# A change to a kernel

A Trainium2 kernel in raw Bass. Each change is traced through the code before it is run; then its result is given, and at the end why.

## The inputs

From the reference program:

~~~python
D_MODEL = 1024
BATCH = 1
SEQ = 512
DEPTH = 2
N_A = DEPTH // 2
N_B = DEPTH - N_A
POOL_WINDOWS = (2, 4, 8, 16)
N_POOL_GROUPS = len(POOL_WINDOWS)
GROUP_CH = D_MODEL // N_POOL_GROUPS
HEAD_DIM = 64
N_Q_HEADS = D_MODEL // HEAD_DIM
N_KV_HEADS = 4
Q_PER_KV = N_Q_HEADS // N_KV_HEADS
WINDOW = 128
BLOCK = 128
ROPE_THETA = 10000.0
ATTN_SCALE = 1.0 / math.sqrt(HEAD_DIM)
NEG_INF = -1e30
D_FF = 2816
CONV_WIDTH = 3
RMS_EPS = 1e-6
N_MIXERS = 2
N_A_LAYERS = (DEPTH + 1) // 2
N_B_LAYERS = DEPTH // 2
NORM_EPS = 1e-5
D_FF_2 = 4 * D_MODEL
N_MOD = 6
S5_WIDTH = D_MODEL
S5_GROUP = 16
S5_GROUPS = S5_WIDTH // S5_GROUP
S5_STATE = 64
S5_CHUNK = 128
S5_DT_MIN = 0.001
S5_DT_MAX = 0.1
M2_D_INNER = 2 * D_MODEL
M2_HEADDIM = 64
M2_HEADS = M2_D_INNER // M2_HEADDIM
M2_GROUPS = 4
M2_HPG = M2_HEADS // M2_GROUPS
M2_STATE = 128
M2_CONV = 4
M2_CHUNK = 128
M2_CONV_DIM = M2_D_INNER + 2 * M2_GROUPS * M2_STATE
M2_IN_DIM = M2_D_INNER + M2_CONV_DIM + M2_HEADS
M2_DT_MIN = 0.001
def setup_inputs(seed=0):
    out = dict(first_inputs(seed))
    for name, value in second_inputs(seed + 1).items():
        if name != "x":
            out[name + "_2"] = value
    return out
def setup_inputs(seed=0):
    import zlib
    import numpy as np
    out = dict(_drawn_inputs(seed))
    spreads = {}
    factors = {'ffn_conv_b': 3.481,
     'norm_mix_g_2': 5.718,
     'norm_mlp_g_2': 3.869,
     's5_lambda_re_2': 64.0,
     's5_lambda_im_2': 64.0,
     's5_log_dt_2': 64.0,
     's5_b_re_2': 64.0,
     's5_b_im_2': 64.0,
     's5_c_re_2': 64.0,
     's5_c_im_2': 64.0,
     's5_b_glu_2': 8.0,
     'm2_conv_b_2': 43.194,
     'm2_d_2': 52.16,
     'm2_norm_g_2': 25.917}
    for name, (base, spread) in spreads.items():
        noise = np.random.default_rng([zlib.crc32(name.encode()), seed]).standard_normal(out[name].shape)
        drawn = base * np.exp(spread * noise) if base else spread * noise
        out[name] = jnp.asarray(drawn.astype(out[name].dtype))
    for name, factor in factors.items():
        out[name] = (out[name] * factor).astype(out[name].dtype)
    return out
~~~

## The kernel

This version passes the check below. Parts that the changes do not touch are left out, as marked.

~~~python
from contextlib import ExitStack, contextmanager
import numpy as np
import concourse.bass as bass
from concourse import mybir
P = 128
T = 512
D = 1024
DC = D // P
FF = 2816
FC = FF // P
FH = FC // 2
MC = 4 * D // P
MH = MC // 2
DI = 2 * D
# ... lines 15 to 17 left out
NB = T // P
TILE = 16 * P
HALF = FH * P
EPS_A, EPS_B = 1e-6, 1e-5
# ... lines 22 to 71 left out
           "coef_re": (15, 0, 2, 4, 6), "coef_im": (16, 1, 3, 5, 7)}
M2_STEP = {name: k + 1 for names in (
    ("dt_copied", "a_exp", "dt_exp", "dt_ln", "acs_hi_done", "rows_copied", "cdec_done"),
    ("dt_abs", "dt_onep", "acs_done", "acs_split", "decay_arg"), ("rows_t", "alast_done")) for k, name in enumerate(names)}
START = {"mod_kept": 1, "xbc_done": 3}
POOL_SET = {name: k + 1 for k, name in enumerate(("ones", "planes", "s5", "rows180", "rows181"))}
def eight(name, n=8):
# ... lines 79 to 87 stand in the diff
    table, n = [], 0
    for pieces in [(8, 2), (8, 8, 8), (8, 2)] + [(8, 2)] * 4:
        for p in pieces:
            n += p
            table.append(n)
    return table[:-1] + [n - 1]
ADDS = norm_adds_table()
# ... lines 95 to 98 left out
    def after(self, k=1):
# ... lines 100 to 116 left out
def build(nc, weights, ada, c_row, vecs, consts, x_in, x_rows, pos_in, s5_b, s5_c, out):
# ... lines 118 to 136 left out
    tg, tv, gl = place("tg", 2 * T), place("tv", 2 * T), place("gl", 2 * T)
    sq, sqsum, rstd = place("sq", 2 * T), place("sqsum", T), place("rstd", T)
    vec, mod = place("vec", NV), place("mod", 2 * ADA)
    gain, rcol = place("gain", DC), place("rcol", NB)
    mod_at = place("mod_at", 2)
    ident, perm, ones = place("ident", P), place("perm", P), place("ones", P)
# ... lines 143 to 145 left out
    ada_w, cond = place("ada_w", TILE, offset=A0 + 56 * KB), place("cond", D, offset=A0 + 24 * KB)
    x_tok = place("x_tok", NB * D, offset=A0)
# ... lines 148 to 166 left out
    b_c, c_c = place("s5_b", D, offset=A0 + 12 * KB), place("s5_c", D, offset=A0 + 16 * KB)
    plane5 = [[place(f"plane{u}{k}", D, offset=A0 + (32 + 8 * u + 4 * k) * KB) for k in range(2)] for u in range(2)]
    prod5 = [place("prod5", D, offset=A0), place("prod5_next", D, offset=A0 + 56 * KB)]
    cross5 = [place("cross5", D, offset=A0 + 8 * KB), place("cross5_next", D, offset=A0 + 60 * KB)]
# ... lines 171 to 173 left out
    b_again = place("b_again", D, offset=A0 + 28 * KB)
    bt_re = place("bt_re", D, offset=S0 + 16 * KB)
    bt_im = [place("bt_im0", T, offset=A0 + 22 * KB), place("bt_im1", T, offset=A0 + 54 * KB)]
    table5 = [place("table5", D, offset=A0 + 24 * KB), gl, tg, tv]
    par5 = [place(f"par5{k}", PAR5, offset=A0 + 9 * k * KB) for k in range(4)]
    tab5 = [place(f"tab5{k}", D, offset=A0 + (36 + 4 * k) * KB) for k in range(3)]
# ... lines 180 to 183 left out
    decay5 = [sqsum, rstd]
    PLANES5 = 10
    par_dram = nc.dram_tensor("par5_dram", (DC * P, PAR5), f32, kind="Internal").ap()
    tab_dram = nc.dram_tensor("tab5_dram", (DC * P, D), f32, kind="Internal").ap()
# ... lines 188 to 227 left out
    ps = nc.psum_tensor("ps", [P, 8 * T], f32).__enter__()
    def bank(b, cols=T, p0=0, p1=P, off=0):
        return ps[p0:p1, b * T + off:b * T + off + cols]
    NORM, SUMS = 4, 6
    TH = T // 2
    KV_SUMS = 7
# ... lines 234 to 236 left out
    def halved(t, c, h):
        return t[:, c * T + h * TH:c * T + (h + 1) * TH]
    def spread(h):
        return bank(NORM + h, TH, off=h * TH)
# ... lines 241 to 260 left out
    def keys(t, j, off=0):
# ... lines 262 to 279 left out
    def sem(name):
        if name not in sems:
            sems[name] = nc.semaphore(name).__enter__()
        return sems[name]
# ... lines 284 to 295 left out
    sq_ready, sq_added, norm_sum_done, std_done = sem("sq_ready"), sem("sq_added"), sem("norm_sum"), sem("std_done")
# ... lines 297 to 311 left out
    def _(sp):
        tokens = lambda b: sp.dma_start(x_tok[:, b * D:(b + 1) * D], x_rows[b * P:(b + 1) * P, :]).then_inc(sem(f"tok_landed{b}"), 16)
# ... lines 314 to 381 left out
        for h, c, n in stores:
            sp.wait_ge(sem("y_ready"), h * DC + c + n)
            sp.dma_start(as3(out[:, c * T:(c + n) * T], n)[:, :, h * TH:(h + 1) * TH],
                         as3(chunk(x, c, n), n)[:, :, h * TH:(h + 1) * TH]).then_inc(sem("y_stored"), 16)
        sp.wait_ge(sem("y_stored"), 16 * len(stores))
    @block.tensor
    def _(pe):
# ... lines 389 to 391 left out
        def kept_busy(n, b=7, off=T - P):
            for _ in range(n):
                nc.tensor.matmul(bank(b, P, off=off), ones[:, :], ones[:, :], start=True, stop=True)
# ... lines 395 to 518 left out
        def norm_sum(h=None):
            pe.wait_ge(sq_added, ADDS[C["sum"].n])
            for b in range(NB)[blocks(h)]:
                last = nc.tensor.matmul(bank(SUMS, 1, off=b), sqsum[:, b * P:(b + 1) * P], ones[:, 0:1], start=True, stop=True)
            last.then_inc(norm_sum_done, 1)
            C["sum"].after()
        def norm_spread(h=None):
            pe.wait_ge(rstd_ready, C["spread"].after())
            for b in range(NB)[blocks(h)]:
                last = nc.tensor.matmul(bank(NORM + (h or 0), P, off=b * P), rcol[:, b:b + 1].broadcast_to([P, P]), ident[:, :],
                                        start=True, stop=True)
            last.then_inc(rstd_spread, 1)
        def start_sum(name, c):
            b0, col = START_SUM[name]
            pe.wait_ge(sem("start_act"), START_STEP[f"{name}_sq{c}"])
            nc.tensor.matmul(bank(b0, TH, off=col), ones[:, :], sq[:, c % 4 * TH:(c % 4 + 1) * TH], start=(c == 0),
                             stop=(c == DC - 1)).then_inc(sem("start_pe") if c < DC - 1 else norm_sum_done, 1)
        def start_col(name, n):
            b0, col = START_COL[name]
            h = int(name[1])
            pe.wait_ge(std_done, n)
            for b in range(2):
                last = nc.tensor.matmul(bank(b0, 1, off=col + b), rstd[0:1, h * TH + b * P:h * TH + (b + 1) * P], ident[0:1, 0:1], start=True, stop=True)
            last.then_inc(sem("start_pe"), 1)
        sum_of, spread_of = [lambda: norm_sum(0), lambda: norm_sum(1)], [lambda: norm_spread(0), lambda: norm_spread(1)]
        def mixer_sums(h, *chunks):
            for c in chunks:
                pe.wait_ge(sem("start_act"), START_STEP[f"s{h}_sq{c}"])
                for b in range(2):
                    o = c % 4 * TH + b * P
                    last = nc.tensor.matmul(bank(SUMS, 1, off=2 * h + b), gl[:, o:o + P], ones[:, 0:1], start=(c == b == 0), stop=(c == DC - 1 and b == 1))
                last.then_inc(norm_sum_done if c == DC - 1 else sem("start_pe"), 1)
        def second_norm():
            mixer_sums(0, *range(DC))
            kept_busy(4)
            spread_of[0]()
            sum_of[1]()
            kept_busy(4)
        def mixer_root():
            mixer_sums(1, 5, 6, 7)
            kept_busy(1)
            spread_of[1]()
            kept_busy(6, 0, TH)
        m1_sum = lambda c: lambda: start_sum("m1", c)
        x1_sum = lambda c: lambda: start_sum("x1", c)
        def x1_last():
# ... lines 565 to 568 left out
            kept_busy(6, 2 * (g.n % 2), TH)
        def late_sums(*chunks):
            for c in chunks:
                pe.wait_ge(sem("start_act"), START_STEP[f"e1_sq{c}"])
                for b in range(2):
                    o = c % 4 * TH + b * P
                    last = nc.tensor.matmul(bank(SUMS, 1, off=2 + b), sq[:, o:o + P], ones[:, 0:1], start=(c == b == 0), stop=(c == DC - 1 and b == 1))
                last.then_inc(norm_sum_done if c == DC - 1 else sem("start_pe"), 1)
        def late_root():
            late_sums(5, 6, 7)
            spread_of[1]()
            kept_busy(6, 2 * (g.n % 2), TH)
        FIRST_HALF = {(0, 0, 0): lambda: kept_busy(6, 2 * (g.n % 2), 0), **{(0, 0, c + 1): m1_sum(c) for c in range(7)}, (1, 0, 0): m1_sum(7), (1, 0, 1): lambda: start_col("m1", 3), (1, 0, 2): spread_of[1],
                      **{(1, 0, c + 3): x1_sum(c) for c in range(5)}, (0, 1, 0): x1_last}
# ... lines 583 to 589 left out
        GLU_IN = {(0, 0, 3): lambda: (kept_busy(5), sum_of[1]()), (0, 0, 6): spread_of[1]}
        def transposed5(s):
# ... lines 592 to 594 left out
            if n == 0:
                kept_busy(8, 6)
# ... lines 597 to 604 left out
        def ffn(layer, hb):
            ab = 2 * FH * layer
            name = f"ffn{layer}_in_a"
            in_pair((name, name), (2, 2), h_hi, h_lo, hb, LATE_HALF if layer else FIRST_HALF, by_rows=bool(layer))
# ... lines 609 to 618 left out
        pe.wait_ge(sem("pool_set"), POOL_SET["ones"])
# ... lines 620 to 622 left out
        for b in range(NB):
            pe.wait_ge(sem("start_dve"), START_STEP[f"band{b}"])
            n = BW if b < NB - 1 else P
            for c in range(DC):
                o = c // 2 * BW
                last = nc.tensor.matmul(bank(c, n, off=b * P), x_tok[:, b * D + c * P:b * D + (c + 1) * P], band_tok[b][:, o:o + n],
# ... lines 629 to 631 left out
        def mixed(grp, h, parts=(0, 1)):
# ... lines 633 to 635 left out
            elif grp < 3:
                pe.wait_ge(sem("start_dve"), START_STEP[f"w_lo{grp}"])
# ... lines 638 to 640 left out
            for m in parts:
                for k in range(2):
                    c = 2 * grp + k
                    pe.wait_ge(pool_d, c + 1)
                    last = products(bank(MIX_BANK[h][grp], TH, off=m * TH), (c * 2 + m) * P, halved(dd_hi, c, h), halved(dd_lo, c, h), k == 0, k == 1)
# ... lines 646 to 668 left out
        kept_busy(6)
        pe.wait_ge(sem("tables_landed"), 48)
        starts("kproj")
        def key_block(h, k):
# ... lines 673 to 675 left out
            for m in range(2):
                last = products(bank(2 + m, TH, off=h * TH), o + (m * DC + k) * P, halved(hi, k, h), halved(lo, k, h), k == 0, k == DC - 1)
            return last
        def value_block(h, k):
            hi, lo = KV_IN[h]
            w0 = ((g.n + 1) % 2) * TILE + k * 256
            for n in (2 * h, 2 * h + 1):
                t0, dst = k * T + n * P, bank(n % 2, 256, off=256 * h)
                nc.tensor.matmul(dst, hi[:, t0:t0 + P], w_hi[:, w0:w0 + 256], start=(k == 0), stop=False)
# ... lines 685 to 725 stand in the diff
            b0, lo = score_bank(j), 0 if n else P
            if j == 0:
                pe.wait_ge(sem("band_set"), 1)
                pe.wait_ge(sem("v_copied"), 1)
                pe.wait_ge(sem("k_copied"), 2)
            elif HELD <= j <= EARLY:
                pe.wait_ge(sem("o_hi"), j - HELD + 1)
# ... lines 733 to 747 left out
        def query_part(t, m, at={}):
            u = (g.n + t) % 2
            pe.wait_ge(w_split, 2 * (g.n + t) + m + 1)
            if t:
                pe.wait_ge(sem("rope_parts"), 2 * t + m + 1)
            for k in range(DC):
                if k in at:
                    at[k]()
                if t == m == 0:
                    pe.wait_ge(h_ready, H_AT["q"] + k + 1)
                last = products(bank(6 + m), u * TILE + (m * DC + k) * P, chunk(h_hi, k), chunk(h_lo, k), k == 0, k == DC - 1)
            last.then_inc(tile_done if m else sem("even_done"), 1)
# ... lines 760 to 768 left out
        def weighed(j):
            n, gkv = UNIT[j]
            first = 0 if n else 1
            if j == EARLY:
                pe.wait_ge(sem("rope_parts"), 10)
                kept_busy(9, output_bank(j), 0)
# ... lines 775 to 783 left out
        def output_part(t, m, h, b, slot, split_at={}, ks=range(DC), first=True, final=True, root_at={}):
            o = slot * TILE
            for k in ks:
# ... lines 787 to 790 left out
                last = products(bank(b, TH, off=m * TH), o + (m * DC + k) * P, halved(h_hi, k, h), halved(h_lo, k, h), first and k == 0, final and k == DC - 1)
# ... lines 792 to 796 left out
                pe.wait_ge(sem("oproj_read"), t)
            if t == lo == 0:
                pe.wait_ge(sem("o_split"), 6 + m)
            last = output_part(t, m, 0, 6, (g.n + t) % 2, {}, range(lo, hi), p != 1, p != 0)
            if m and hi == DC:
                last.then_inc(tile_done if t < 2 else sem("oproj_half"), 1)
        def keys_turned():
# ... lines 804 to 810 stand in the diff
        for s in range(2, 8):
            query_part(s // 2, s % 2)
            scores(s - 2)
            if s > 2:
                turned(s - 3)
            rope_part(6 + s % 2, chunk(tg, s % 2))
            if s > 3:
# ... lines 818 to 825 left out
        for j in range(EARLY + 1, UNITS):
# ... lines 827 to 829 left out
            if j == UNITS - 1:
                pe.wait_ge(sem("oproj_read"), 4)
                kept_busy(4, 6)
# ... lines 833 to 893 left out
        def glu_high(*chunks):
            if 0 in chunks:
# ... lines 896 to 900 left out
            for k in chunks:
# ... lines 902 to 906 left out
        def glu_low(*chunks):
            for k in chunks:
# ... lines 909 to 971 left out
        def rows_turned(s):
# ... lines 973 to 979 left out
            nc.tensor.matmul(bank(7, P), ones[0:32, :], alast[0:32, :], start=True, stop=True).then_inc(sem("m2_pe"), 1)
# ... lines 981 to 1113 left out
        def last_sum():
            pe.wait_ge(sq_added, ADDS[C["sum"].n])
            for b in (2, 3):
                nc.tensor.matmul(bank(SUMS, 1, off=b), sqsum[:, b * P:(b + 1) * P], ones[:, 0:1], start=(b == 2), stop=False)
            kept_busy(2)
            pe.wait_ge(sq_ready, ADDS[C["sum"].n] + 1)
            for b in (2, 3):
                last = nc.tensor.matmul(bank(SUMS, 1, off=b), halved(sq, 1, 1)[:, (b - 2) * P:(b - 1) * P], ones[:, 0:1], start=False, stop=(b == 3))
            last.then_inc(norm_sum_done, 1)
            C["sum"].after()
        last_sum()
        kept_busy(1)
        spread_of[1]()
    @block.scalar
    def _(act):
# ... lines 1129 to 1131 left out
        def split_hi(parts=(0, 1)):
# ... lines 1133 to 1139 left out
            for part in parts:
                o = u * TILE + part * TILE // 2
                nc.scalar.activation(w_hi[:, o:o + TILE // 2], raw[:, o:o + TILE // 2], ACT.Copy).then_inc(w_hi_done, 1)
# ... lines 1143 to 1163 left out
                step()
            for _ in range(left - 2 * n):
                step()
        def square(src, dst, **scaled):
            if C["sq"].n > 1:
                act.wait_ge(sq_added, C["sq"].now(1))
            nc.scalar.activation(dst, src, ACT.Square, **scaled).then_inc(sq_ready, 1)
# ... lines 1171 to 1180 stand in the diff
                square(chunk(x, c), chunk(sq, c % 2))
        def x_halves(h, *chunks):
            for c in chunks:
                act.wait_ge(x_ready, C["x"].after())
                square_half(x, c, h)
        def split_halves(h, chunks, dst, shift=None):
            for c in chunks:
# ... lines 1188 to 1190 left out
                nc.scalar.activation(halved(dst, c, h), tg[:, s * TH:(s + 1) * TH], ACT.Identity, bias=0.0 if shift is None else shift(c)).then_inc(h_hi_done, 1)
        def mixer_squares(h, *chunks):
            for c in chunks:
                act.wait_ge(x_ready, C["x"].after())
                if c >= 4:
                    act.wait_ge(sem("start_pe"), START_STEP[f"s{h}_sum{c - 4}"])
                nc.scalar.activation(gl[:, c % 4 * TH:(c % 4 + 1) * TH], halved(x, c, h), ACT.Square).then_inc(sem("start_act"), 1)
        def second_norm(f_half, eps, dst, shift=None):
            f_half(0, 0)
            f_half(1, 0)
            norm_std(EPS_A, 0)
# ... lines 1202 to 1210 left out
            norm_std(eps, 0)
            split_hi((0,))
            split_halves(0, range(4), dst, shift)
            norm_std(EPS_A, 1)
            split_halves(0, range(4, DC), dst, shift)
            split_hi((1,))
            mixer_squares(1, *range(DC))
            norm_std(eps, 1)
            split_halves(1, range(DC), dst, shift)
            g.after(2)
        def stream_hi(c, h):
            act.wait_ge(x_ready, C["x"].after())
            nc.scalar.activation(halved(KV_IN[h][0], c, h), halved(x, c, h), ACT.Identity, scale=v("kv_norm", c)).then_inc(h_hi_done, 1)
# ... lines 1224 to 1231 stand in the diff
            norm_std(EPS_A, 0)
            split_hi()
            stream_hi(0, 0)
            stream_squares(0, 0)
            f_half(0, 1)
            for c in (1, 2):
                stream_hi(c, 0)
# ... lines 1239 to 1242 left out
            f_half(1, 1)
            stream_hi(4, 0)
            stream_hi(5, 0)
            norm_std(EPS_A, 1)
            stream_hi(6, 0)
            stream_squares(0, 4)
            stream_hi(7, 0)
# ... lines 1250 to 1255 stand in the diff
            stream_hi(6, 1)
            stream_hi(7, 1)
            g.after(2)
        def single_norm(f_half, dst, shift, gate=None, second_first=False):
            f_half(0, 0)
            f_half(1, 0)
            norm_std(EPS_B, 0)
# ... lines 1263 to 1276 left out
            norm_std(EPS_B, 1)
# ... lines 1278 to 1288 left out
        def split_norm(dst, shift=None, at=None):
            for c in range(DC):
# ... lines 1291 to 1294 left out
                nc.scalar.activation(chunk(dst, c), chunk(tg, c % 2), ACT.Identity, bias=b).then_inc(h_hi_done, 1)
        def sv(k):
            return small[:, k * 32:(k + 1) * 32]
        def start_step(name, ins):
            ins.then_inc(sem("start_act"), 1)
            return START_STEP[name]
        act.wait_ge(sem("pool_set"), POOL_SET["ones"])
        nc.scalar.activation(tok_ss[:, NB:], ones[:, 0:1], ACT.Sqrt)
        for b in range(NB):
            act.wait_ge(sem(f"tok_landed{b}"), 16)
            at = start_step(f"sq{b}", nc.scalar.activation(sq[:, :], x_tok[:, b * D:(b + 1) * D], ACT.Square, accum_out=tok_ss[:, b:b + 1]))
            act.wait_ge(sem("start_act"), at)
            start_step(f"std{b}", nc.scalar.activation(rcol[:, b:b + 1], tok_ss[:, b:b + 1], ACT.Sqrt, bias=EPS_A, scale=1.0 / D))
        act.wait_ge(raw_landed[0], C["land0"].after(16))
        for grp in range(4):
            ins = nc.scalar.activation(w_hi[:, grp * T:(grp + 1) * T], raw[:, grp * T:(grp + 1) * T], ACT.Copy)
# ... lines 1311 to 1315 left out
        for c in range(DC):
            act.wait_ge(sem("start_pe"), START_STEP[f"d{c}"])
            nc.scalar.activation(chunk(dd_hi, c), bank(c), ACT.Identity, scale=v("mix_pre", c)).then_inc(sem("pool_dhi"), 1)
        def start_square(name, c, src, **scaled):
            if c >= 4:
                act.wait_ge(sem("start_pe"), START_STEP[f"{name}_sum{c - 4}"])
            start_step(f"{name}_sq{c}", nc.scalar.activation(sq[:, c % 4 * TH:(c % 4 + 1) * TH], src, ACT.Square, **scaled))
        def mixed_copy(grp):
            act.wait_ge(tile_done, grp + 1)
            for m in range(2):
                ins = nc.scalar.activation(halved(f, 2 * grp + m, 1), bank(MIX_BANK[1][grp], TH, off=m * TH), ACT.Identity,
                                           scale=v("pool_scale", 2 * grp + m))
            ins.then_inc(pool_out, 1)
        def start_std(name):
            b0, col = START_SUM[name]
            h = int(name[1])
            act.wait_ge(norm_sum_done, C["norm"].after())
            nc.scalar.activation(rstd[0:1, h * TH:(h + 1) * TH], bank(b0, TH, 0, 1, off=col), ACT.Sqrt, bias=EPS_A).then_inc(std_done, 1)
# ... lines 1334 to 1336 left out
        for grp in range(4):
            act.wait_ge(sem("start_pe"), START_STEP[f"mixed{grp}"])
            for m in range(2):
                start_square("m0", 2 * grp + m, bank(grp, TH, off=m * TH), scale=v("pool_scale", 2 * grp + m))
        start_std("m0")
        act.wait_ge(rstd_spread, 1)
        start_step("rstd_copied", nc.scalar.activation(halved(sqsum, 0, 0), spread(0), ACT.Copy))
# ... lines 1344 to 1371 left out
        def decay_functions():
            act.wait_ge(sem("s5_angles"), 1)
            nc.scalar.activation(sv(6), sv(1), ACT.Exp)
            nc.scalar.activation(sv(7), sv(4), ACT.Tanh, scale=0.5)
            nc.scalar.activation(sv(8), sv(3), ACT.Sin)
            nc.scalar.activation(sv(9), sv(3), ACT.Sin, scale=0.5).then_inc(sem("s5_funcs"), 1)
        def rope_sines(s):
            if s == 5:
                act.wait_ge(sem("angles"), 1)
                nc.scalar.activation(cosT[:, :], sinT[:, :], ACT.Sin, scale=0.5).then_inc(sem("half_sin"), 1)
                nc.scalar.activation(chunk(tv, 1), sinT[:, :], ACT.Sin).then_inc(sem("full_sin"), 1)
        def ffn(layer):
            wcol, bcol = 3 * 2 * FC * layer, 2 * FC * layer
            hidden = Count()
            def conv_glu(u):
                j = hidden.now()
                for m, t in ((0, tg), (1, tv)):
                    nc.scalar.activation(chunk(t, u), bank(2 * u + m), ACT.Identity,
                                         scale=v("conv_w", j + (wcol + 2 * 2 * FC + m * FC)),
                                         bias=v("conv_b", j + (bcol + m * FC))).then_inc(conv_pre, 1)
                split_hi()
                act.wait_ge(gate_conv, C["conv"].after())
                nc.scalar.activation(chunk(gl, u), chunk(tg, u), ACT.Gelu_apprx_tanh).then_inc(gelu_done, 1)
                act.wait_ge(prod_done, C["prod"].after())
                nc.scalar.activation(chunk(a_hi, slot.now()), chunk(gl, u), ACT.Copy).then_inc(a_hi_done, 1)
# ... lines 1397 to 1399 left out
            def copy_out(u):
                nc.scalar.activation(chunk(f, out_chunk.now()), bank(2 * u), ACT.Copy).then_inc(acc_free["act"], 1)
# ... lines 1402 to 1412 left out
            def transposed5(s):
# ... lines 1414 to 1420 left out
                nc.scalar.activation(bt_re[:, :], ps[:, 6 * T:8 * T], ACT.Copy).then_inc(sem("b5_copied"), 1)
                act.wait_ge(sem("bt_psum"), 2 * n + 2)
                for k in range(2):
                    ins = nc.scalar.activation(bt_im[k][:, :], bank(4 + k), ACT.Copy)
# ... lines 1425 to 1431 left out
            def tables5(s):
                for j in ((0, 1), (2, 3), (4,), (5,), (6,), (7,))[s]:
# ... lines 1434 to 1436 left out
                    nc.scalar.activation(cos, sin, ACT.Sin, scale=3.1415925).then_inc(sem("half5"), 1)
                    nc.scalar.activation(sin, sin, ACT.Sin, scale=6.283185)
# ... lines 1439 to 1441 left out
                    nc.scalar.activation(cos, cos, ACT.Identity, scale=-2.0, bias=1.0).then_inc(sem("table5"), 1)
# ... lines 1443 to 1459 left out
                stream_norm(f_half)
        ffn(0)
        rope_done, qraw = sem("rope_done"), sem("qraw")
        def query_hi(*chunks):
            for c in chunks:
                nc.scalar.activation(chunk(h_hi, c), chunk(x, c), ACT.Identity, scale=v("mix_pre", 8 + c)).then_inc(h_hi_done, 1)
        act.wait_ge(sem("kv_half"), 1)
# ... lines 1467 to 1474 stand in the diff
            nc.scalar.activation(key_raw(m), bank(2 + m), ACT.Copy).then_inc(qraw, 1)
        g.after()
        act.wait_ge(tile_done, tile_at(g.n))
        act.wait_ge(rstd_ready, C["norm"].n)
        for n in range(NB):
            ins = nc.scalar.activation(v_tok[:, (n + 1) * 256:(n + 2) * 256], bank(n % 2, 256, off=256 * (n // 2)), ACT.Identity, scale=rcol[:, n:n + 1])
        ins.then_inc(sem("v_copied"), 1)
# ... lines 1482 to 1485 left out
        nc.scalar.activation(unit_r[:, :], ident[:, :], ACT.Copy)
        nc.scalar.activation(band_r[:, :], masks[:, 256:512], ACT.Copy).then_inc(sem("band_set"), 1)
        def exps(j):
# ... lines 1489 to 1494 left out
            for hh in range(4):
                o = (j % 2) * 1024 + hh * 256 + lo
                nc.scalar.activation(s_sb[:, o:o + 256 - lo], bank(b0 + hh // 2, 256 - lo, off=256 * (hh % 2) + lo), ACT.Exp, scale=0.125,
                                     bias=mx[:, b + 4 + hh:b + 5 + hh], accum_out=mx[:, b + 12 + hh:b + 13 + hh])
            nc.scalar.activation(mx[:, b + 16:b + 20], mx[:, b + 8:b + 12], ACT.Exp).then_inc(sem("exp_done"), 1)
        def query_raw(t, m):
# ... lines 1501 to 1506 left out
            nc.scalar.activation(chunk(tg, m), bank(6 + m), ACT.Copy).then_inc(qraw, 1)
        def copy_weights(j):
# ... lines 1509 to 1515 left out
            nc.scalar.activation(p_t[:, (j % 2) * 1024 + lo:(j % 2) * 1024 + 1024], ps[:, b0 * T + lo:(b0 + 2) * T], ACT.Copy).then_inc(sem("pt_copied"), 1)
        def output_hi(j):
            act.wait_ge(sem("o_done"), j + 1)
            nc.scalar.activation(head_block(h_hi, j), as3(bank(output_bank(j), 256), 2), ACT.Copy).then_inc(sem("o_hi"), 1)
        def output_held(j):
            act.wait_ge(sem("o_done"), j + 1)
            nc.scalar.activation(held(j), as3(bank(output_bank(j), 256), 2), ACT.Copy).then_inc(sem("o_hi"), 1)
        def held_hi(j):
            act.wait_ge(sem("o_hi"), j + 1)
            nc.scalar.activation(head_block(h_hi, j), held(j), ACT.Copy).then_inc(sem("o_hi"), 1)
        def take(t, h, b):
            for m in range(2):
                square(bank(b, TH, off=m * TH), halved(sq, m, h))
            for m in range(2):
                ins = nc.scalar.activation(halved(f, 2 * t + m, h), bank(b, TH, off=m * TH), ACT.Copy)
# ... lines 1531 to 1536 left out
        for m in range(2):
            act.wait_ge(rope_done, m + 1)
            for half in range(2):
                dst0 = (2 * m + half) * (P + T) + P
                for to in range(2):
                    ins = nc.scalar.activation(kdup[64 * to:64 * to + 64, dst0:dst0 + T],
                                               sq[64 * half:64 * half + 64, m * T:(m + 1) * T], ACT.Copy)
# ... lines 1544 to 1576 left out
        norm_std(EPS_A, 0)
# ... lines 1578 to 1582 left out
        norm_std(EPS_A, 0)
# ... lines 1584 to 1592 left out
        norm_std(EPS_A, 1)
        for c in range(DC):
            act.wait_ge(x_ready, C["x"].after())
            if c < 4:
                act.wait_ge(norm_sum_done, C["norm"].n)
            else:
                act.wait_ge(sem("start_pe"), START_STEP[f"e1_sum{c - 4}"])
            nc.scalar.activation(sq[:, c % 4 * TH:(c % 4 + 1) * TH], halved(x, c, 1), ACT.Square).then_inc(sem("start_act"), 1)
        norm_std(EPS_A, 1)
# ... lines 1602 to 1610 left out
        def decays5(j):
# ... lines 1612 to 1614 left out
            nc.scalar.activation(as3(decay5[j % 2][:, :], 4)[:, :, 1:], row, ACT.Copy).then_inc(sem("decay_set"), 1)
        def feature5(m):
# ... lines 1617 to 1622 left out
            nc.scalar.activation(by_token(chunk(f, m)), in_order(bank(m if m < 4 else m % 2)), ACT.Copy).then_inc(sem("u_ready"), 1)
        def kernels5(j):
# ... lines 1625 to 1627 left out
            for i in range(4):
                rows = slice(32 * i, 32 * i + 32)
                nc.scalar.activation(as3(k5[j % 2], Q5)[rows, :, rows], as3(bank(2 + (j + 1) % 2, P, 32 * i, 32 * i + 32), Q5),
                                     ACT.Copy).then_inc(sem("k5_copied"), 1)
# ... lines 1632 to 1634 left out
        def hi5(j):
            act.wait_ge(sem("y5_read"), j + 1)
            nc.scalar.activation(chunk(h_hi, j), chunk(f, j), ACT.Copy).then_inc(h_hi_done, 1)
# ... lines 1638 to 1661 left out
        def glu(u, first=None):
            j, b = oc.now(), 2 * u if first is None else first
            nc.scalar.activation(chunk(tg, u), bank(b), ACT.Identity, bias=v("b_glu", j)).then_inc(sem("glu_pre"), 1)
            nc.scalar.activation(chunk(tv, u), bank(b + 1), ACT.Sigmoid, bias=v("b_glu", j + DC)).then_inc(sem("glu_pre"), 1)
# ... lines 1666 to 1674 left out
        def gate_half(t, h):
# ... lines 1676 to 1680 left out
            nc.scalar.activation(halved(gl, u, h), bank(2 * u, TH, off=h * TH), ACT.Identity, bias=v("b_glu", j)).then_inc(sem("glu_pre"), 1)
            nc.scalar.activation(halved(tv, u, h), bank(2 * u + 1, TH, off=h * TH), ACT.Sigmoid, bias=v("b_glu", j + DC)).then_inc(sem("glu_pre"), 1)
# ... lines 1683 to 1687 left out
        def mlp(layer):
            ar = Count(4 * FH + 2 * MH * layer)
            rsq = Count(2 * MH * layer)
            def relu(u):
# ... lines 1692 to 1694 left out
                for t in (tg, tv):
                    act.wait_ge(sem("relu_sq"), rsq.after())
                    nc.scalar.activation(chunk(a_hi, hc.now()), chunk(t, u), ACT.Copy).then_inc(a_hi_done, 1)
# ... lines 1698 to 1728 left out
        nc.scalar.activation(dt_v, bank(2 * (g.n % 2), T, 0, 32), ACT.Identity, bias=v("dt_bias", 0, 32)).then_inc(sem("m2_act"), 1)
# ... lines 1730 to 1732 left out
        def conv_silu(u):
            act.wait_ge(sem("xbc_done"), xd.now(2))
            for m, t in ((0, tg), (1, tv)):
                nc.scalar.activation(chunk(t, u), bank(2 * u + m), ACT.Identity, scale=v("m2_conv_w", xc.now() + (3 * XC + m)),
                                     bias=v("m2_conv_b", xc.now() + m)).then_inc(conv_pre, 1)
            split_hi()
            act.wait_ge(gate_conv, gc.after())
            nc.scalar.activation(chunk(xbc, xc.now()), chunk(tg, u), ACT.Silu).then_inc(sem("xbc_done"), 1)
# ... lines 1741 to 1744 left out
        def softplus_parts(s):
            if s == 0:
                act.wait_ge(sem("m2_dve"), M2_STEP["dt_abs"])
                nc.scalar.activation(dt_e, dt_z, ACT.Exp, scale=-1.0).then_inc(sem("m2_act"), 1)
# ... lines 1749 to 1751 left out
        def decay_parts(s):
            if s == 0:
                act.wait_ge(sem("m2_dve"), M2_STEP["acs_done"])
                nc.scalar.activation(acs_part[0], acs_row, ACT.Copy).then_inc(sem("m2_act"), 1)
            elif s == 2:
# ... lines 1757 to 1759 left out
                nc.scalar.activation(dt_t[:, :], bank(6, P, off=P), ACT.Copy).then_inc(sem("m2_act"), 1)
            elif s == 3:
# ... lines 1762 to 1764 left out
                nc.scalar.activation(cdec[:, :], bank(7, P), ACT.Exp, scale=float(D)).then_inc(sem("m2_act"), 1)
# ... lines 1766 to 1768 left out
        def last_taps():
            act.wait_ge(tile_done, tile_at(g.now()))
            for m, b in enumerate(LAST_X_BANKS):
                nc.scalar.activation(chunk(x_taps, m), bank(b), ACT.Identity, scale=v("m2_conv_w", xc.n + (3 * XC + m)),
                                     bias=v("m2_conv_b", xc.n + m)).then_inc(conv_pre, 1)
# ... lines 1774 to 1779 left out
        def bc_copy(i):
# ... lines 1781 to 1784 left out
            nc.scalar.activation(bc_tok[:, :], bank(7, 2 * P), ACT.Copy).then_inc(sem("bc_copied"), 1)
        def below(i, a):
# ... lines 1787 to 1790 left out
            nc.scalar.activation(lm, bank(6), ACT.Relu, scale=-1.0).then_inc(sem("below"), 1)
        def decays(i, a, made=False):
# ... lines 1793 to 1796 left out
            nc.scalar.activation(lm, lm, ACT.Exp, scale=-1.0).then_inc(sem("exps"), 1)
        def gate_tanh(i):
# ... lines 1799 to 1805 left out
            nc.scalar.activation(z_gate[:, :], bank(4), ACT.Tanh, scale=0.5).then_inc(sem("tanh_done"), 1)
# ... lines 1807 to 1809 left out
        def y_features(i):
# ... lines 1811 to 1814 left out
            for q_ in range(4):
                ins = nc.scalar.activation(y_scaled[:, q_ * P:(q_ + 1) * P], bank(3, P, off=q_ * P), ACT.Identity,
                                           scale=v("m2_norm", 4 * grp + q_))
            ins.then_inc(sem("yn_done"), 1)
            act.wait_ge(sem("yn_done"), i + 1)
            nc.scalar.activation(y_block(a_hi, i), as3(y_scaled[:, :], 4), ACT.Copy).then_inc(sem("y_hi"), 1)
# ... lines 1821 to 1858 left out
    def _(dve):
# ... lines 1860 to 1910 left out
        def rstd_of(h=None):
            dve.wait_ge(std_done, C["norm"].after())
            nc.vector.reciprocal(rcol[:, blocks(h)], rcol[:, blocks(h)]).then_inc(rstd_ready, 1)
# ... lines 1914 to 1939 left out
        def post_halves(h, chunks, gains, src=None, ready=None, rstd_all=None):
            steps = []
            for i in range(len(chunks) + 1):
# ... lines 1943 to 1947 left out
                if i:
                    xc = halved(x, chunks[i - 1], h)
                    dve.wait_ge(dve_step, steps[i - 1])
                    nc.vector.tensor_tensor(xc, xc, halved(f, chunks[i - 1], h), ADD).then_inc(x_ready, 1)
# ... lines 1952 to 2056 left out
        for b in range(NB):
            dve.wait_ge(sem("start_act"), START_STEP[f"std{b}"])
            dve.wait_ge(dve_step, mark(nc.vector.reciprocal(rcol[:, b:b + 1], rcol[:, b:b + 1])))
# ... lines 2060 to 2064 left out
        def pool_w_lo(grp):
            if grp < 3:
                dve.wait_ge(sem("start_act"), START_STEP[f"w_hi{grp}"])
# ... lines 2068 to 2084 left out
        def start_rstd(name):
# ... lines 2086 to 2088 left out
            dve.wait_ge(sem("start_pe"), START_STEP[f"{name}_col"])
            nc.vector.reciprocal(rcol[:, 2 * h:2 * h + 2], bank(b0, 2, off=col)).then_inc(rstd_ready, 1)
        start_rstd("m0")
        rstd_on_all()
        dve.wait_ge(sem("start_act"), START_STEP["rstd_copied"])
# ... lines 2094 to 2282 left out
        def ffn(layer):
# ... lines 2284 to 2347 left out
                    tiles(f"ffn{layer}_out_b", add_out, (out_chunk, 1), splits="last", then=more_turns5 if layer else constants5, last=2)
            def add_half(t, h):
                free, u = evacuated(t, h)
                d = halved(f, 6 + t, h)
                nc.vector.tensor_tensor(d, d, bank(2 * u, TH, off=h * TH), ADD).then_inc(free, 1)
# ... lines 2353 to 2503 left out
        def turn_out(j):
# ... lines 2505 to 2512 left out
            nc.vector.tensor_tensor(blocks4(tg), on_both(sin), blocks4(v), MUL).then_inc(sem("turned_out"), 1)
        def join_out(j):
            t = t5[j % 2]
            dve.wait_ge(sem("turned_out"), j + 1)
            nc.vector.tensor_tensor(t[:, 0:T], t[:, 0:T], tg[:, T:2 * T], SUB).then_inc(sem("t_re"), 1)
            nc.vector.tensor_tensor(t[:, T:2 * T], t[:, T:2 * T], tg[:, 0:T], ADD).then_inc(sem("t_im"), 1)
# ... lines 2519 to 2549 left out
        def glu(u):
# ... lines 2551 to 2553 left out
            nc.vector.scalar_tensor_tensor(xx, chunk(tg, u), mod[:, bass.ds(oc.now() + 16, 1)], xx, MUL, ADD).then_inc(acc_free["dve"], 1)
# ... lines 2555 to 2564 left out
        def mlp(layer):
# ... lines 2566 to 2588 left out
            def residual_half(t, h):
                free, u = evacuated(t, h)
                xx, at = halved(x, 6 + t, h), ADA * layer + 46 + t
                nc.vector.scalar_tensor_tensor(xx, bank(2 * u, TH, off=h * TH), mod[:, at:at + 1], xx, MUL, ADD).then_inc(free, 1)
            if layer == 0:
                single_norm(residual_half, lambda c: gain[:, c:c + 1], lambda c: mod[:, ADA + c:ADA + c + 1])
            else:
# ... lines 2596 to 2608 left out
                for c, n in ((0, 4), (4, 2), (6, 2)):
                    on_all = spread(1).rearrange("p (o t) -> p o t", o=1).broadcast_to([P, n, TH])
                    second = lambda t: as3(chunk(t, c, n), n)[:, :, TH:T]
                    nc.vector.tensor_tensor(second(x), second(f), on_all, MUL).then_inc(sem("y_ready"), n)
# ... lines 2613 to 2669 left out
        def decay_parts(s):
# ... lines 2671 to 2673 left out
            elif s == 2:
                dve.wait_ge(sem("m2_act"), M2_STEP["rows_copied"])
                dve.wait_ge(sem("m2_pe"), M2_STEP["alast_done"])
                nc.vector.scalar_tensor_tensor(decay[:, :], bank(7, P), float(D), acs_t[:, :], MUL, SUB).then_inc(sem("m2_dve"), 1)
# ... lines 2678 to 2780 left out
        def residual_half(t, h):
            free, u = evacuated(t, h)
            xx = halved(x, 6 + t, h)
            nc.vector.scalar_tensor_tensor(xx, bank(2 * u, TH, off=h * TH), mod[:, ADA + 22 + t:ADA + 23 + t], xx, MUL, ADD).then_inc(free, 1)
# ... lines 2785 to 2787 left out
    def _(gp):
# ... lines 2789 to 2791 left out
        def zero(done, cols=slice(0, T)):
            if done:
                gp.wait_ge(norm_sum_done, done)
            gp.memset(sqsum[:, cols], 0.0).then_inc(sq_zero, 1)
# ... lines 2796 to 2817 left out
        def single_adds(second=(6, 7)):
# ... lines 2819 to 2910 left out
        gp.wait_ge(norm_sum_done, C["norm"].n)
# ... lines 2912 to 3124 left out
~~~

## The check

Each version is built for the chip and then run in the instruction-level simulator with its race detector on. The run must end, and the outputs must be finite and agree with the reference within bounds. A version can fail by a data race, a semaphore race, a deadlock, NaN or inf, wrong values, a read of memory that it has not written, or a refusal by the build. The simulator fills memory that was never written with NaN and refuses most reads of bytes that still belong to an earlier tile.

## Change 1, to the kernel above

~~~diff
--- before.py
+++ after.py
@@ -79,9 +79,9 @@
     return tuple(f"{name}{c}" for c in range(n))
 START_STEP = {name: k + 1 for names in (
     ("sq0", "std0", "sq1", "std1", "sq2", "std2", "sq3", "std3", "w_hi0", "w_hi1", "w_hi2")
-    + eight("m0_sq") + ("rstd_copied",) + eight("x0_sq") + eight("m1_sq") + eight("x1_sq") + eight("k0_sq") + eight("k1_sq") + eight("e1_sq") + eight("s0_sq") + eight("s1_sq"),
+    + eight("m0_sq") + ("rstd_copied",) + eight("x0_sq") + eight("m1_sq") + eight("x1_sq") + eight("k0_sq") + ("k0_part",) + eight("k1_sq") + ("k1_part",) + eight("e1_sq") + eight("s0_sq") + eight("s1_sq"),
     eight("d") + eight("mixed", 3) + eight("m0_sum", 4) + ("mixed3", "m0_sum4", "m0_sum5", "m0_sum6", "m0_col")
-    + eight("x0_sum", 7) + ("x0_col",) + eight("m1_sum", 7) + ("m1_col",) + eight("x1_sum", 7) + ("x1_col",) + eight("k0_sum") + eight("k1_sum", 7) + eight("e1_sum", 7) + eight("s0_sum", 7) + eight("s1_sum", 7),
+    + eight("x0_sum", 7) + ("x0_col",) + eight("m1_sum", 7) + ("m1_col",) + eight("x1_sum", 7) + ("x1_col",) + ("k0_batch0", "k0_batch1", "k1_batch0", "k1_batch1") + eight("e1_sum", 7) + eight("s0_sum", 7) + eight("s1_sum", 7),
     eight("band", 4) + eight("w_lo", 3)) for k, name in enumerate(names)}
 FULL, FA, FB, XA, XB = "full", "fa", "fb", "xa", "xb"
 def norm_adds_table():
@@ -685,41 +685,50 @@
                 nc.tensor.matmul(dst, hi[:, t0:t0 + P], w_lo[:, w0:w0 + 256], start=False, stop=False)
                 last = nc.tensor.matmul(dst, lo[:, t0:t0 + P], w_hi[:, w0:w0 + 256], start=False, stop=(k == DC - 1))
             return last
-        def stream_sums(h, *chunks):
-            for c in chunks:
-                pe.wait_ge(sem("start_act"), START_STEP[f"k{h}_sq{c}"])
-                for b in range(2):
-                    o = c % 4 * TH + b * P
-                    last = nc.tensor.matmul(bank(KV_SUMS, 1, off=2 * h + b), tg[:, o:o + P], ones[:, 0:1],
-                                            start=(h == c == b == 0), stop=(h == b == 1 and c == DC - 1))
-                last.then_inc(norm_sum_done if h and c == DC - 1 else sem("start_pe"), 1)
+        def stream_batch(h, second):
+            pe.wait_ge(sem("start_act"), START_STEP[f"k{h}_sq{4 * second + 3}"])
+            if h and not second:
+                pe.wait_ge(sem("start_act"), START_STEP["k0_part"])
+            for i in range(4):
+                last = nc.tensor.matmul(bank(KV_SUMS, TH, 32 * i, 32 * i + 32), ones[:, 0:32], tg[:, i * TH:(i + 1) * TH], start=not second, stop=bool(second))
+            last.then_inc(sem("start_pe"), 1)
+        def stream_col(h):
+            pe.wait_ge(sem("start_act"), START_STEP[f"k{h}_part"])
+            for b in range(2):
+                o = h * TH + b * P
+                last = nc.tensor.matmul(bank(KV_SUMS, 1, off=TH + 2 * h + b), sqsum[:, o:o + P], ones[:, 0:1], start=True, stop=True)
+            if h:
+                last.then_inc(norm_sum_done, 1)
         pe.wait_ge(w_split, 2 * (g.n + 1))
         for k in range(4):
             if k == 3:
                 kept_busy(3)
             key_block(0, k)
-        stream_sums(0, 0, 1, 2, 3)
+        stream_batch(0, 0)
         sum_of[1]()
+        kept_busy(2, SUMS, TH)
         pe.wait_ge(w_split, 2 * (g.n + 2))
         pe.wait_ge(acc_free["dve"], freed["dve"]["kproj"])
         for k in range(4):
             value_block(0, k)
         for k in range(4, DC):
-            if k == 7:
+            if k == 6:
                 spread_of[1]()
             key_block(0, k)
             last = value_block(0, k)
         last.then_inc(sem("kv_half"), 1)
-        stream_sums(0, 4, 5, 6, 7)
+        stream_batch(0, 1)
         for k in range(6):
+            if k == 2:
+                stream_col(0)
             key_block(1, k)
             value_block(1, k)
-        stream_sums(1, 0, 1, 2, 3)
+        stream_batch(1, 0)
         key_block(1, 6)
         key_block(1, 7).then_inc(tile_done, 1)
         value_block(1, 6)
         value_block(1, 7).then_inc(tile_done, 1)
-        stream_sums(1, 4, 5, 6, 7)
+        stream_batch(1, 1)
         g.after(2)
         def scores(j):
             n, gkv = UNIT[j]
@@ -804,7 +813,7 @@
             pe.wait_ge(sem("angles"), 2)
             rope_part(4, key_raw(0))
             rope_part(5, key_raw(1))
-        query_part(0, 0, {7: norm_spread})
+        query_part(0, 0, {2: lambda: stream_col(1), 7: norm_spread})
         query_part(0, 1, {2: keys_turned})
         rope_part(6, chunk(tg, 0))
         rope_part(7, chunk(tg, 1))
@@ -1171,10 +1180,10 @@
             C["sq"].after()
         def square_half(src, c, h):
             square(halved(src, c, h), halved(sq, c % 2, h))
-        def norm_std(eps, h=None, scale=1.0, sums=SUMS):
+        def norm_std(eps, h=None, scale=1.0, sums=SUMS, off=0):
             act.wait_ge(norm_sum_done, C["norm"].after())
             b = blocks(h)
-            nc.scalar.activation(rcol[:, b], bank(sums, b.stop - b.start, off=b.start), ACT.Sqrt, bias=eps, scale=scale).then_inc(std_done, 1)
+            nc.scalar.activation(rcol[:, b], bank(sums, b.stop - b.start, off=off + b.start), ACT.Sqrt, bias=eps, scale=scale).then_inc(std_done, 1)
         def x_squares():
             for c in range(DC):
                 act.wait_ge(x_ready, C["x"].after())
@@ -1224,8 +1233,11 @@
         def stream_squares(h, *chunks):
             for c in chunks:
                 if h or c >= 4:
-                    act.wait_ge(sem("start_pe"), START_STEP[f"k{h}_sum{c - 4}" if c >= 4 else f"k0_sum{c + 4}"])
+                    act.wait_ge(sem("start_pe"), START_STEP[f"k{h}_batch0" if c >= 4 else "k0_batch1"])
                 nc.scalar.activation(tg[:, c % 4 * TH:(c % 4 + 1) * TH], halved(x, c, h), ACT.Square).then_inc(sem("start_act"), 1)
+        def stream_part(h):
+            act.wait_ge(sem("start_pe"), START_STEP[f"k{h}_batch1"])
+            nc.scalar.activation(halved(sqsum, 0, h), bank(KV_SUMS, TH), ACT.Copy).then_inc(sem("start_act"), 1)
         def stream_norm(f_half):
             f_half(0, 0)
             f_half(1, 0)
@@ -1250,6 +1262,7 @@
             stream_squares(0, 5, 6, 7)
             stream_hi(0, 1)
             stream_hi(1, 1)
+            stream_part(0)
             for c in range(2, 6):
                 stream_hi(c, 1)
                 stream_squares(1, c - 2)
@@ -1467,8 +1480,9 @@
         query_hi(0, 1, 2, 3, 4)
         stream_squares(1, 4, 5, 6, 7)
         split_hi()
+        stream_part(1)
         query_hi(5)
-        norm_std(EPS_A, sums=KV_SUMS)
+        norm_std(EPS_A, scale=D / 32.0, sums=KV_SUMS, off=TH)
         query_hi(6, 7)
         act.wait_ge(tile_done, tile_at(g.n))
         for m in range(2):
~~~

### Trace

1. The diff, hunk by hunk.
- `START_STEP`: adds `k0_part`, `k1_part` to the `start_act` list; replaces the 15 names `k0_sum*`, `k1_sum*` in the `start_pe` list by four `batch` names.
- TensorE: `stream_sums` becomes `stream_batch` (bank 7, columns 0..255, partitions 32i..32i+31, reads `tg`) and `stream_col` (bank 7, columns 256+2h+b, reads `sqsum`); adds `kept_busy(2, SUMS, TH)` on bank 6; moves `spread_of[1]` from k=7 to k=6.
- `query_part(0, 0)` gains `stream_col(1)` at k=2.
- `norm_std` gains `off`.
- ScalarE: `stream_squares` waits on batch names; new `stream_part` copies bank 7 into `halved(sqsum, 0, h)`.
- `stream_part(0)` is placed after `stream_hi(1, 1)`.
- `stream_part(1)` is placed after `split_hi()`; the final `norm_std` gets `scale=D / 32.0`, `off=TH`.

2. Counts. Do the tables match the order of increments? On `start_act`: squares k0 0..4, then 5, 6, 7, `stream_part(0)`, squares k1 0..3 (c-2 for c=2..5), k1 4..7, `stream_part(1)`. The table reads `k0_sq`, `k0_part`, `k1_sq`, `k1_part`: the same order. On `start_pe` the code issues batches (0,0), (0,1), (1,0), (1,1), one increment each, as listed. `norm_sum_done` loses the increment of the last old sum and gains one in `stream_col(1)`; the total is unchanged.

3. Cycles. Batch (0,0) needs `k0_sq3`, which has no wait. `k0_sq4` needs `k0_batch0`. Batch (0,1) needs `k0_sq7`; `stream_part(0)` needs `k0_batch1`; `stream_col(0)` at k=2 needs `k0_part`, which ScalarE issues after `stream_hi(1, 1)` and which depends on nothing later in TensorE's stream. `stream_col(1)` sits before k=2 of `query_part(0, 0)`; k=0 and 1 need `query_hi(0, 1)`, issued before `stream_part(1)`. `norm_spread` at k=7 follows `stream_col(1)`, so `norm_std` is fed. The moved `spread_of[1]` needs ScalarE's `norm_std(EPS_A, 1)`, printed after `stream_hi(5, 0)` and before `stream_hi(6, 0)`, so k=6 is early enough. No cycle forms.

4. Values. `square` takes no 1/D and `norm_std` defaults to `scale=1.0`; `cdec` multiplies a product with `ones` by `float(D)`. So `ones` holds 1/D. Quadrant i of bank 7 receives (S_i + S_{i+4})/D on each of 32 partitions. `stream_col` sums 128 partitions times 1/D: 32·S/D². Times D/32 gives S/D, the mean square. The scale is right.

5. Accumulation. For h=0, `second=0`: four matmuls with `start=True` on partitions 0, 32, 64, 96. The Trainium skill (PSUM — Partial Sum Buffer) states that a first matmul clears bits only over its bank and the quadrants it writes, and that groups in different quadrants of one bank are independent. Could another start on bank 7 fall between the two batches? `kept_busy(3)` (bank 7, columns 384..511) comes before batch (0,0); `stream_col(0)` comes after batch (0,1) and before batch (1,0); `stream_col(1)` after batch (1,1). None intervenes. In `stream_col`, b=1 clears the bits of column 256 but not its data, and nothing accumulates there. Columns 256 and 257 survive the batches of h=1, which write 0..255, and `norm_std` reads `off=256+0`, four columns. Output starts 0/32/64/96 are column tile positions, and all four use the full 128 rows, so there is no row-tile clash.

6. Bank 7 between engines. `stream_part(0)` reads after `k0_batch1`; the next TensorE write, `stream_col(0)`, waits for `k0_part`, and batch (1,0) waits for it again. `stream_part(1)` reads after `k1_batch1`; TensorE meanwhile writes bank 6 (`bank(6 + m)`, m=0) until `stream_col(1)` waits for `k1_part`. `norm_std` reads after `norm_sum_done`; `query_part(0, 1)` writes bank 7 only after `norm_spread` has waited for `rstd_ready`. Ordered throughout.

7. `tg` reuse. Squares 4..7 of half h overwrite slots 0..3 after `k{h}_batch0`, carried by the last of four matmuls; that PSUM page's companion rule has matmuls complete in program order. Squares 0..3 of h=1 wait for `k0_batch1`. Closed by those two waits.

8. `sqsum` as new staging. Who touched it before? `sum_of[1]` reads columns 256..511 on TensorE, and the h=0 sum read 0..255 earlier; both precede batch (0,1), so `k0_batch1` orders them before either copy. The adds that filled it precede those sums through `sq_added`. `stream_col` reads only what `stream_part` wrote. The next user is GpSimd's `zero`, which waits on `norm_sum_done` at a count set by its callers; those lines are left out. A count that includes the `stream_col(1)` increment orders both copies and both reads.

9. The new `kept_busy(2, SUMS, TH)`. The sequence is:
`sum_of[1]()` writes `bank(SUMS, 1, off=b)` for b=2, 3 and ends in `last.then_inc(norm_sum_done, 1)`.
`kept_busy(2, SUMS, TH)` writes `bank(6, P, off=256)`, columns 256..383, all 128 partitions, with no wait and no increment.
ScalarE's `norm_std(EPS_A, 1)` does `act.wait_ge(norm_sum_done, ...)` and reads `bank(6, 2, off=2)`, all 128 partitions.
Is that read ordered against the two filler matmuls? The increment sits on the sum's last matmul, so it releases ScalarE just as the fillers start. ScalarE's earlier waits in the printed lines are `x_ready` and batch counts; `k0_batch0` precedes the fillers and its wait comes after `norm_std` anyway. The fillers do not wait for `std_done`. The bytes differ (columns 2..3 against 256..383), but the Trainium skill (PSUM — Partial Sum Buffer) states that a TensorE write and a ScalarE read in one bank and quadrant collide even at disjoint columns, and that the guard must be by bank and quadrant. Before the change TensorE wrote banks 0 to 3 after this sum; other fillers printed after a sum, as in `second_norm` and `last_sum`, use the default bank 7. Bank 7 now holds the open batch groups, so the filler went to bank 6, the one ScalarE is reading. The pair is unordered on every schedule. ScalarE's lines 1239 to 1242 are left out.

10. The moved `spread_of[1]` writes bank 5 (`NORM + 1`, columns 256..511) after `rstd_ready`; it now precedes `key_block(0, 6)` only, which writes banks 2 and 3. Its prior readers of bank 5 belong to an earlier norm whose waits are left out; one block earlier adds no printed hazard.

11. Weighing. Counts, cycles, scale, accumulation bits and bank 7 all close on printed lines. The build has no printed ground for refusal: fp32 copies, legal quadrant starts. The `sqsum` zeroing is only a possible later fault. The first fault met is in step 9: filler matmuls write bank 6 while `norm_std(EPS_A, 1)` reads it, with no semaphore between them. The version is expected to fail as a data race, a PSUM bank conflict.

Verdict before the run: it fails with a data race (chance of passing: 33 in 100).

### Result

The version failed with a data race.

~~~text
PsumBankConflict: PSUM bank conflict (core 0): Activation READ(ps) and the earlier PE WRITE(ps) both use PSUM bank 6, partitions 0-31, and nothing orders them: the earlier instruction is PE instruction #1995 and engine Activation is only synchronized with PE instructions through #1993.
Prior Instruction I-2459 :  PE Matmult out=[dt.float32@ps_set+3328:[[4096, 128], [1, 128]]] in=[dt.float32@ones_71_set:[[128, 128], [1, 128]], dt.float32@ones_71_set:[[128, 128], [1, 128]]] start_tensor_calc=True stop_tensor_calc=True tile_size=(128, 128) tile_position=(0, 0) 
Current Instruction I-11749 : ACT Activation wait:S[norm_sum]>=6 out=[dt.float32@rcol_67_set+2:[[4, 128], [1, 2]]] in=[dt.float32@ps_set+3074:[[4096, 128], [1, 2]], 0.000001, 1, 0] func=ActivationFunctionType.Sqrt  update:S[std_done]++1
~~~

## Trying a fix

Step 9 found this fault. The message's PE write at `ps_set+3328` is bank 6, column 256, a filler of `kept_busy(2, SUMS, TH)`; the Activation read at `ps_set+3074` is column 2, `norm_std(EPS_A, 1)` waiting for `norm_sum` 6. PE #1995 lies beyond the synchronized #1993.

~~~diff
--- before.py
+++ after.py
@@ -707,5 +707,5 @@
         stream_batch(0, 0)
         sum_of[1]()
-        kept_busy(2, SUMS, TH)
+        kept_busy(2, NORM + 1, TH)
         pe.wait_ge(w_split, 2 * (g.n + 2))
         pe.wait_ge(acc_free["dve"], freed["dve"]["kproj"])
~~~

Bank 5 is next written by `spread_of[1]`, on the same queue, so the fillers leave the read of bank 6 alone and disturb no open sum in banks 2, 3 or 7. Earlier readers of bank 5 likely precede the `x_ready` steps behind `k0_sq3`, for which TensorE has waited. The larger risk is hidden: left-out GpSimd lines may zero `sqsum` before `stream_col(1)` has read it, which keeps the chance moderate. Chance of passing: 66 in 100.

The patched version passed the check.

The run confirms that the fillers in bank 5 collide with no read and that the staging in `sqsum` raised no fault; the patched version was not run on a chip. The patch cures the fault and adds no wait, so both fillers may still overlap the `Sqrt`, now in another bank. That earlier readers of bank 5 were done was a guess at left-out lines. Issuing the fillers before `sum_of[1]()` would also put them ahead of the increment that releases the read.

## Why change 1 failed

The deciding rule is in the Trainium skill (PSUM — Partial Sum Buffer): two engines must not use one bank and quadrant at once, even at disjoint columns. Before the change no filler stood after this sum, and the next matmuls wrote banks 0 to 3. The fillers after a sum in `second_norm` and after `last_sum()` use bank 7.

A chip would be harmed when the two overlap: the page reports status 1004 and wrong read data (not run).

The trace in hindsight. Step 9 decided it; its banks and columns match the message. Two slips did not affect it. Step 9, "earlier waits in the printed lines are `x_ready` and batch counts": no batch wait is printed before `norm_std(EPS_A, 1)`; the first comes with `stream_squares(0, 4)`. The list also omits the `norm_sum_done` wait of `norm_std(EPS_A, 0)`. Step 10, "precedes `key_block(0, 6)` only": the move also crosses `value_block(0, 6)`, banks 0 and 1. Steps 2, 3, 8, 9 and 10 rested partly on left-out lines, and step 4 inferred `ones` = 1/D. The message shows that the omitted ScalarE lines order nothing here. The patched version keeps the `D / 32.0` scale, the `sqsum` staging and the moved spread, so those doubts close in the simulator.

To carry over. When filler matmuls are added to keep TensorE busy, check their PSUM bank and quadrants against the read or write that the preceding increment releases on another engine. Disjoint columns do not separate the two; order the fillers before or after that access, for example by issuing them before the incrementing matmul or making them wait for that access, or use another bank or quadrants that it does not touch.
